# A change to a kernel

A Trainium2 kernel in Tile for eight cores. Each change is traced through the code before it is run; then its result is given, and at the end why.

## The inputs

From the reference program:

~~~python
D_MODEL = 1024
BATCH = 1
SEQ = 128
DEPTH = 2
DEC_BATCH = 1
DEC_SEQ = 512
PAST_LEN = 256
GRID_W = 64
MIX_WIDTH = D_MODEL
ATT_WIDTH = MIX_WIDTH // 2
CONV_WIDTH = MIX_WIDTH - ATT_WIDTH
N_ATT_HEADS = 4
V_HEAD_DIM = ATT_WIDTH // N_ATT_HEADS
QK_HEAD_DIM = V_HEAD_DIM // 2
N_CONV_GROUPS = 8
CONV_K = 3
ROPE_BASE = 10000.0
D_FF = 2816
N_EXPERTS = 8
TOP_K = 2
D_FF_EXPERT = 1408
N_DENSE = (DEPTH + 1) // 2
N_MOE = DEPTH // 2
N_MOD = 6
Q_BLOCK = 128
NORM_EPS = 1e-6
IN_COLS = 3 * ATT_WIDTH + 3 * CONV_WIDTH
kernel_name = 'hybrid_diffattn_shortconv_prefix_dit_step'
_drawn_inputs = setup_float32
def setup_float32(seed: int = 0) -> dict:
    key = jax.random.key(0)
    ks = jax.random.split(key, 21)
    f32 = jnp.float32
    def nrm(k, shape, s):
        return jax.random.normal(k, shape, f32) * s
    return {
        'x_prompt': nrm(ks[0], (BATCH, SEQ, D_MODEL), 1.0),
        'x_sample': nrm(ks[1], (DEC_BATCH, DEC_SEQ, D_MODEL), 1.0),
        'cache_k': nrm(ks[2], (DEC_BATCH, DEPTH, PAST_LEN, N_ATT_HEADS, 2, QK_HEAD_DIM), 1.0),
        'cache_v': nrm(ks[3], (DEC_BATCH, DEPTH, PAST_LEN, N_ATT_HEADS, V_HEAD_DIM), 1.0),
        'c': nrm(ks[4], (DEC_BATCH, D_MODEL), 1.0),
        'c_ctx': nrm(ks[5], (D_MODEL,), 1.0),
        'w_ada': nrm(ks[6], (DEPTH, D_MODEL, N_MOD * D_MODEL), 0.5 * D_MODEL ** -0.5),
        'b_ada': nrm(ks[7], (DEPTH, N_MOD * D_MODEL), 0.01),
        'norm_mix_g': 1.0 + nrm(ks[8], (DEPTH, D_MODEL), 0.02),
        'norm_ffn_g': 1.0 + nrm(ks[9], (DEPTH, D_MODEL), 0.02),
        'w_in': nrm(ks[10], (DEPTH, D_MODEL, IN_COLS), D_MODEL ** -0.5),
        'lambda_qk': nrm(ks[11], (DEPTH, 4, QK_HEAD_DIM), 0.1),
        'subln_g': 1.0 + nrm(ks[12], (DEPTH, V_HEAD_DIM), 0.02),
        'conv_w': nrm(ks[13], (DEPTH, CONV_K, CONV_WIDTH), CONV_K ** -0.5),
        'w_out': nrm(ks[14], (DEPTH, MIX_WIDTH, D_MODEL), MIX_WIDTH ** -0.5),
        'w_gu_dense': nrm(ks[15], (N_DENSE, D_MODEL, 2 * D_FF), D_MODEL ** -0.5),
        'w_down_dense': nrm(ks[16], (N_DENSE, D_FF, D_MODEL), D_FF ** -0.5),
        'w_router': nrm(ks[17], (N_MOE, D_MODEL, N_EXPERTS), D_MODEL ** -0.5),
        'w_gu_moe': nrm(ks[18], (N_MOE, N_EXPERTS, D_MODEL, 2 * D_FF_EXPERT), D_MODEL ** -0.5),
        'w_down_moe': nrm(ks[19], (N_MOE, N_EXPERTS, D_FF_EXPERT, D_MODEL), D_FF_EXPERT ** -0.5),
        'final_g': 1.0 + nrm(ks[20], (D_MODEL,), 0.02),
    }
def setup_float32(seed=0):
    import zlib
    import numpy as np
    out = dict(_drawn_inputs(seed))
    spreads = {}
    factors = {'norm_mix_g': 2.804,
     'norm_ffn_g': 3.576,
     'subln_g': 24.885,
     'final_g': 8.812,
     'cache_k': 8.0,
     'cache_v': 8.0}
    for name, (base, spread) in spreads.items():
        noise = np.random.default_rng([zlib.crc32(name.encode()), seed]).standard_normal(out[name].shape)
        drawn = base * np.exp(spread * noise) if base else spread * noise
        out[name] = __import__('jax').numpy.asarray(drawn.astype(out[name].dtype))
    for name, factor in factors.items():
        out[name] = (out[name] * factor).astype(out[name].dtype)
    return out
def setup_inputs():
    return {k: jnp.asarray(v).astype(jnp.bfloat16) for k, v in setup_float32(0).items()}
~~~

## The kernel

This version passes the check below. Parts that the changes do not touch are left out, as marked.

~~~python
import math
import numpy as np
import concourse.bass as bass
import concourse.tile as tile
from concourse import mybir
from concourse.libnrt import PhysicalAddress
from concourse.replica_groups import get_dma_mask_from_physical, logical_to_physical_core_id
AF = mybir.ActivationFunctionType
ALU = mybir.AluOpType
AX = mybir.AxisListType
BF = mybir.dt.bfloat16
F16 = mybir.dt.float16
F32 = mybir.dt.float32
I32 = mybir.dt.int32
GROUPS = [list(range(8))]
ALL = ("core_a", "core_b", "hbm")
EPS = 1e-6
CAP = 32
REST = 48
def input_shard_spec():
    return {
        "x_prompt": (None, ALL, None),
        "x_sample": (None, ALL, None),
        "c": (None, ALL),
        "c_ctx": (ALL,),
        "w_ada": (None, ALL, None),
        "w_down_dense": (None, ALL, None),
        "w_gu_moe": (None, ALL, None, None),
        "w_down_moe": (None, ALL, None, None),
    }
def _consts():
# ... lines 32 to 43 left out
    c16[:, 384:640] = np.tile(np.arange(1, 33), 8)[None, :]
    c16[:, 640:1024] = np.tile(np.arange(33, 81), 8)[None, :]
# ... lines 46 to 49 left out
    for d in range(64):
        ang[d] = (row if d < 32 else col) * freqs[d % 16]
    cs = np.zeros((128, 1024), np.float32)
    cs[0:64, 0:512] = np.cos(ang) * 0.125
# ... lines 54 to 57 left out
def kernel(tc, ins, outs):
    from contextlib import ExitStack
    es = ExitStack()
    with es:
        es.enter_context(tc.manual_schedule())
        _body(tc, ins, outs, es, ExitStack)
def _body(tc, ins, outs, es, ExitStack):
    nc = tc.nc
    V, S, T = nc.vector, nc.scalar, nc.tensor
    y_p, y_s, new_k, new_v = outs
    c16_np, cs_np = _consts()
    c16_d = nc.inline_tensor(c16_np, name="c16")
    cs_d = nc.inline_tensor(cs_np, name="cs")
    arena = es.enter_context(tc.sbuf_pool(name="arena", bufs=1))
    st = es.enter_context(tc.sbuf_pool(name="st", bufs=1))
    wk = es.enter_context(tc.sbuf_pool(name="wk", bufs=2))
    early = ExitStack()
    wp = early.enter_context(tc.sbuf_pool(name="wp", bufs=1))
    mx = early.enter_context(tc.sbuf_pool(name="mx", bufs=1))
    big = es.enter_context(tc.psum_pool(name="big", bufs=2))
    sml = [es.enter_context(tc.psum_pool(name=f"sml{i}", bufs=1)) for i in range(4)]
    turn = [0]
    def pair(dt=F32, n=1024):
        return big.tile([128, n], dt, name="pair", tag="pair")
    def sbank(dt=F32, n=512, i=None):
        if i is None:
            i = turn[0] % 4
        turn[0] = i + 1
        return sml[i].tile([128, n], dt, name="sbank", tag="sbank")
    dma = nc.sync.dma_start
    SYNC = mybir.DependencyInfo(mybir.DependencyClass.Sync, mybir.DependencyReason.DATA)
    flight = []
    gates = []
    lim = [2.6]
    def load(out, in_, slow=False):
        d = dma(out=out, in_=in_)
        n = 2
        for s in out.shape:
            n *= s
        t = n / (180e3 if slow else 330e3)
        for g in gates:
            tc.add_manual_dep(d.ins, g.ins.name, SYNC, reason="paced load")
        gates.clear()
        acc = t
        for e, et in reversed(flight):
            acc += et
            if acc > lim[0]:
                tc.add_manual_dep(d.ins, e.ins.name, SYNC, reason="paced load")
                break
        flight.append((d, t))
        return d
    c16 = st.tile([128, 1024], F16, name="c16t")
    crow = wp.tile([2, 128], BF, name="crow")
    dma(out=crow[0:1, :], in_=ins["c_ctx"][:].unsqueeze(0))
    dma(out=crow[1:2, :], in_=ins["c"][:, :])
    ada = arena.tile([128, 2, 6144], BF, name="ada", offset=0)
    load(ada[:, 0, 0:2048], ins["w_ada"][0, :, 0:2048])
    dma(out=c16[:, 0:128], in_=c16_d[:, 0:128])
    xr = arena.tile([80, 1024], BF, name="xr", offset=61440)
    vrow = wp.tile([34, 128], BF, name="vrow")
    brow = wp.tile([96, 128], BF, name="brow")
    adma = nc.scalar.dma_start
    S.preload_act_table_set("natural_log_exp_and_others")
    adma(out=xr[16:80, :], in_=ins["x_sample"][0])
    adma(out=xr[0:16, :], in_=ins["x_prompt"][0])
    pid = nc.sync.partition_id()
    hd = nc.sync.snap(pid // 2) if hasattr(nc.sync, "snap") else pid // 2
    win = [arena.tile([128, 8, 512], BF, name="win0", offset=24576), wp.tile([128, 8, 512], BF, name="win1")]
    ck = wp.tile([128, 2, 2, 64], BF, name="ck")
    cv = wp.tile([128, 2, 2, 128], BF, name="cv")
    def win_piece(l, j):
        src = ins["w_in"][l].rearrange("(k p) c -> p k c", p=128)
        if j < 6:
            o = (0, 512, 1024, 2048, 2560, 1536)[j]
            load(win[l][:, :, j * 64:(j + 1) * 64], src[:, :, bass.ds(pid * 64 + o, 64)], True)
        else:
            load(win[l][:, :, 384:512], src[:, :, bass.ds(hd * 128 + 1024, 128)], True)
    def load_ctx(l):
        load(ck[:, l], ins["cache_k"][0, l].rearrange("(t p) h s d -> p t (h s d)", p=128)[:, :, bass.ds(pid * 64, 64)], True)
        load(cv[:, l], ins["cache_v"][0, l].rearrange("(t p) h d -> p t (h d)", p=128)[:, :, bass.ds(hd * 128, 128)], True)
    cw_row = wp.tile([6, 64], BF, name="cw_row")
    dma(out=cw_row[:], in_=ins["conv_w"][:, :, :].rearrange("l j c -> (l j) c")[:, bass.ds(pid * 64, 64)])
    lq = wp.tile([128, 512], BF, name="lq")
    cs = wp.tile([128, 1024], F32, name="cst")
    lim[0] = 100.0
    win_piece(0, 0)
    def loads_first(gate):
        gates.append(gate)
        win_piece(0, 1)
        gates.append(gate)
        load(ck[:, 0], ins["cache_k"][0, 0].rearrange("(t p) h s d -> p t (h s d)", p=128)[:, :, bass.ds(pid * 64, 64)], True)
        for q in range(2):
            gates.append(gate)
            load(cs[:, q * 512:q * 512 + 512], cs_d[:, q * 512:q * 512 + 512])
    wr = st.tile([128, 8, 8], BF, name="wr")
    def loads_start(gate):
        dma(out=c16[:, 128:384], in_=c16_d[:, 128:384])
        lim[0] = 4.8
        gates.append(gate)
        win_piece(0, 3)
        win_piece(0, 4)
        win_piece(0, 6)
        load(cv[:, 0], ins["cache_v"][0, 0].rearrange("(t p) h d -> p t (h d)", p=128)[:, :, bass.ds(hd * 128, 128)], True)
        dma(out=lq[:], in_=ins["lambda_qk"][:, :, :].rearrange("l j d -> (l j d)").unsqueeze(0).to_broadcast([128, 512]))
        win_piece(0, 5)
        dma(out=c16[:, 384:1024], in_=c16_d[:, 384:1024])
        dma(out=wr[:], in_=ins["w_router"][0].rearrange("(k p) e -> p k e", p=128))
    wout = [arena.tile([128, 8, 1024], BF, name="wo0", offset=45056), wp.tile([128, 8, 1024], BF, name="wo1")]
    def load_wout(l):
        src = ins["w_out"][l].rearrange("(k p) c -> p k c", p=128)
        for q in (2, 3, 0, 1):
            load(wout[l][:, q * 2:q * 2 + 2, :], src[:, q * 2:q * 2 + 2, :])
    gu = wp.tile([128, 8, 704], BF, name="gu")
    wd = wp.tile([128, 3, 1024], BF, name="wd")
    def loads_mixer0(gate):
        gates.append(gate)
        for q in range(2):
            load(ada[:, 0, 2048 + q * 2048:4096 + q * 2048], ins["w_ada"][0, :, 2048 + q * 2048:4096 + q * 2048])
        load_wout(0)
        gsrc = ins["w_gu_dense"][0].rearrange("(k p) c -> p k c", p=128)
        load_gu(0, 2)
    def load_gu(q0, q1, gate=None):
        if gate:
            gates.append(gate)
        gsrc = ins["w_gu_dense"][0].rearrange("(k p) c -> p k c", p=128)
        for q in range(q0, q1):
            k = slice(q * 2, q * 2 + 2)
            load(gu[:, k, 0:352], gsrc[:, k, bass.ds(pid * 352, 352)])
            load(gu[:, k, 352:704], gsrc[:, k, bass.ds(pid * 352 + 2816, 352)])
    mg = []
    def loads_dense(gate):
        gates.append(gate)
        load(wd[:, 0:2, :], ins["w_down_dense"][0, 0:256, :].rearrange("(k p) c -> p k c", p=128))
        load(wd[0:96, 2, :], ins["w_down_dense"][0, 256:352, :])
        for q in range(3):
            load(ada[:, 1, q * 2048:2048 + q * 2048], ins["w_ada"][1, :, q * 2048:2048 + q * 2048])
        for j in (0, 1, 6, 3, 4, 5):
            win_piece(1, j)
        load_ctx(1)
        load_wout(1)
    def load_mg(k0, k1, gate):
        gates.append(gate)
        for k in range(k0, k1):
            t_ = arena.tile([128, 2816], BF, name=f"mg{k}", offset=k * 5632)
            load(t_[:, 0:1408], ins["w_gu_moe"][0, 0, k * 128:(k + 1) * 128, 0:1408])
            load(t_[:, 1408:2816], ins["w_gu_moe"][0, 0, k * 128:(k + 1) * 128, 1408:2816])
            mg.append(t_)
    mdh = []
    def load_md(gate):
        gates.append(gate)
        md = arena.tile([128, 11, 1024], BF, name="md", offset=45056)
        mdh.append(md)
        src = ins["w_down_moe"][0, 0].rearrange("(k p) c -> p k c", p=128)
        for a, b in ((0, 2), (2, 4), (4, 6), (6, 8), (8, 10), (10, 11)):
            load(md[:, a:b, :], src[:, a:b, :])
    id16 = c16[:, 0:128]
    perm16 = c16[:, 128:256]
    tri16 = c16[:, 256:384]
    idbf = st.tile([128, 128], BF, name="idbf")
    id2 = st.tile([2, 2], BF, name="id2")
    V.memset(id2[:, 0:1], 0.0)
    V.memset(id2[0:1, 0:1], 1.0)
    V.memset(id2[:, 1:2], 1.0)
    V.memset(id2[0:1, 1:2], 0.0)
    ones_bf = st.tile([128, 128], BF, name="ones_bf")
    V.memset(ones_bf[:], 1.0)
    ones16 = st.tile([128, 128], F16, name="ones16")
    V.memset(ones16[:], 1.0)
    epst = st.tile([128, 1], F32, name="epst")
    V.memset(epst[:], EPS)
    up = wp.tile([64, 2 + 128], F16, name="up")
    us = wp.tile([64, 2 + 512], F16, name="us")
    V.memset(up[:], 0.0)
    V.memset(us[:], 0.0)
    id32 = st.tile([128, 128], F32, name="id32")
    junk = st.tile([128, 512], F16, name="junk")
    V.memset(junk[:], 0.0)
    def warm(n):
        ps = sbank()
        for _ in range(n):
            T.matmul(ps[:], lhsT=junk[:, 0:128], rhs=junk[:], start=True, stop=True)
    ps = sbank(BF, 1024)
    T.transpose(ps[:, 0:2], crow[:], id2[:])
    cT = st.tile([128, 2], F32, name="cT")
    V.tensor_copy(out=cT[:], in_=ps[:, 0:2])
    sgm = st.tile([128, 2], F32, name="sgm")
    S.activation(out=sgm[:], in_=cT[:], func=AF.Exp, scale=-1.0)
    adma(out=brow[:], in_=ins["b_ada"][:, :].rearrange("l (t p) -> (l t) p", p=128))
    adma(out=vrow[0:16, :], in_=ins["norm_mix_g"][:, :].rearrange("l (t p) -> (l t) p", p=128))
    adma(out=vrow[16:32, :], in_=ins["norm_ffn_g"][:, :].rearrange("l (t p) -> (l t) p", p=128))
    adma(out=vrow[32:34, :], in_=ins["subln_g"][:, :])
    V.tensor_scalar(out=sgm[:], in0=sgm[:], scalar1=1.0, scalar2=None, op0=ALU.add)
    V.reciprocal(out=sgm[:], in_=sgm[:])
    sc16 = st.tile([128, 2], F16, name="sc16")
    V.tensor_tensor(out=sc16[:], in0=cT[:], in1=sgm[:], op=ALU.mult)
    V.tensor_copy(out=idbf[:], in_=id16)
    nc.gpsimd.tensor_copy(out=id32[:], in_=id16)
    modp = wp.tile([128, 192], F32, name="modp")
    modg = [arena.tile([128, 8, 32], F32, name="modg0", offset=63488),
            wp.tile([128, 8, 64], F32, name="modg1"), wp.tile([128, 8, 96], F32, name="modg2")]
    mods = st.tile([128, 96, 2], F32, name="mods")
    MR = ((0, 16), (16, 48), (48, 96))
    def exchange(dsts, srcs, patterns, kind="repeat", outs_=None):
        with tc.collective(replica_groups=GROUPS, shared_outs=outs_ or dsts, sems=len(dsts)) as cc:
            incs = [cc.remote_dma_broadcast_einops(d, s, remote_sem=cc.sems[i], **{kind: p})
                    for i, (d, s, p) in enumerate(zip(dsts, srcs, patterns))]
            for i, d in enumerate(dsts):
                cc.wait_inc(cc.sems[i], incs[i], acquire=[d])
    def mod_mms(i):
        t0, t1 = MR[i]
        ps = pair() if i == 1 else sbank()
        for t in range(t0, t1):
            l, tt = t // 48, t % 48
            T.matmul(ps[:, 2 * t:2 * t + 2], lhsT=ada[:, l, tt * 128:(tt + 1) * 128], rhs=sc16[:], start=True, stop=True)
        return ps
    def mod_copy(i, ps):
        t0, t1 = MR[i]
        return V.tensor_copy(out=modp[:, 2 * t0:2 * t1], in_=ps[:, 2 * t0:2 * t1])
    def mod_part(i):
        d = mod_copy(i, mod_mms(i))
        mod_send(i)
        return d
    def mod_send(i, cc=None):
        t0, t1 = MR[i]
        if cc is None:
            exchange([modg[i][:]], [modp[:, 2 * t0:2 * t1]], ["R p f -> S p R f"])
        else:
            inc = cc.remote_dma_broadcast_einops(modg[i][:], modp[:, 2 * t0:2 * t1], remote_sem=cc.sems[2], repeat="R p f -> S p R f")
            cc.wait_inc(cc.sems[2], inc, acquire=[modg[i][:]])
    def mod_fin(i):
        t0, t1 = MR[i]
        n = t1 - t0
        V.tensor_reduce(out=mods[:, t0:t1, :].rearrange("p t c -> p (t c)"),
                        in_=modg[i][:].rearrange("p r f -> p f r"), axis=AX.X, op=ALU.add)
        V.tensor_tensor(out=mods[:, t0:t1, :], in0=mods[:, t0:t1, :],
                        in1=bT[:, t0:t1].unsqueeze(2).to_broadcast([128, n, 2]), op=ALU.add)
    loads_first(mod_part(0))
    xT = st.tile([128, 8, 80], F32, name="xT")
    ps = pair(BF, 2048)
    for k in range(8):
        T.transpose(ps[:, k * 80:(k + 1) * 80], xr[:, k * 128:(k + 1) * 128], idbf[0:80, 0:80])
    T.transpose(ps[:, 1024:1024 + 34], vrow[:], idbf[0:34, 0:34])
    T.transpose(ps[:, 1152:1152 + 96], brow[:], idbf[0:96, 0:96])
    S.activation(out=xT[:].rearrange("p k t -> p (k t)"), in_=ps[:, 0:640], func=AF.Copy)
    vT = st.tile([128, 34], F32, name="vT")
    V.tensor_copy(out=vT[:], in_=ps[:, 1024:1058])
    bT = st.tile([128, 96], F32, name="bT")
    V.tensor_copy(out=bT[:], in_=ps[:, 1152:1248])
    A = st.tile([128, 4, 8, 5], F32, name="A")
    m5 = st.tile([128, 8, 8, 5], F32, name="m5")
    def bc(ap, n):
        sh = list(ap.shape)
        return ap.to_broadcast(sh[:-1] + [n])
    def make_A(i, l, m, goff):
        src = mods[:, l * 48 + m * 8:l * 48 + m * 8 + 8, :]
        gv = vT[:, goff:goff + 8].unsqueeze(2)
        for a_, b_, c_ in ((0, 1, 0), (1, 5, 1)):
            V.scalar_tensor_tensor(out=A[:, i, :, a_:b_], in0=bc(src[:, :, c_:c_ + 1], b_ - a_), scalar=1.0, in1=bc(gv, b_ - a_), op0=ALU.add, op1=ALU.mult)
    def make_m5(i, l, m):
        src = mods[:, l * 48 + m * 8:l * 48 + m * 8 + 8, :]
        for a_, b_, c_ in ((0, 1, 0), (1, 5, 1)):
            V.tensor_copy(out=m5[:, i, :, a_:b_], in_=bc(src[:, :, c_:c_ + 1], b_ - a_))
    def g5(ap):
        return ap.unsqueeze(3).to_broadcast([128, ap.shape[1], 5, 16])
    def t5(ap):
        return ap.rearrange("p k (g t) -> p k g t", g=5)
    def mod(l, m):
        return mods[:, l * 48 + m * 8:l * 48 + m * 8 + 8, :]
    CR = ((0, 16, 0), (16, 80, 1))
    sqt = {}
    def square_half(half):
        ms = slice(half * 4, half * 4 + 4)
        sq = wk.tile([128, 320], BF, name="sq", tag=f"sq{half}")
        S.activation(out=sq[:], in_=xT[:, ms, :].rearrange("p k t -> p (k t)"), func=AF.Square)
        sqt[half] = sq
    def rstd(parts, scale):
        ps = sbank()
        n = parts[0].shape[-1]
        for i, p in enumerate(parts):
            T.matmul(ps[:, 0:n], lhsT=ones_bf[:], rhs=p, start=(i == 0), stop=(i == len(parts) - 1))
        rs = wk.tile([128, 320], F32, name="rs", tag="rs")
        S.activation(out=rs[:, 0:n], in_=ps[:, 0:n], func=AF.Ln, scale=scale, bias=epst[:])
        S.activation(out=rs[:, 0:n], in_=rs[:, 0:n], func=AF.Exp, scale=-0.5)
        return rs
    def stat_parts():
        return [sqt[h][:, k * 80:(k + 1) * 80] for h in range(2) for k in range(4)]
    KP = (slice(0, 2), slice(2, 5), slice(5, 8))
    def norm_mod(i, B, after=None):
        xa = wk.tile([128, 8, 80], F32, name="xa", tag="xa")
        V.tensor_tensor(out=t5(xa[:]), in0=t5(xT[:]), in1=g5(A[:, i]), op=ALU.mult)
        rs = rstd(stat_parts(), 1.0 / 1024)
        h = wk.tile([128, 8, 80], F16, name="h", tag="h")
        last = None
        pieces = [(ms, V) for ms in KP] if i < 3 else [(slice(0, 3), V), (slice(3, 6), V), (slice(6, 8), nc.gpsimd)]
        for ms, E in pieces:
            n = ms.stop - ms.start
# ... lines 354 to 358 left out
    hA = st.tile([128, 5120], F16, name="hA")
    hsA = hA[:, 0:4096].rearrange("p (k f) -> p k f", k=8)
    hpA = hA[:, 4096:5120].rearrange("p (k f) -> p k f", k=8)
    def gather_h(h):
        hsv = hsA.rearrange("p k (r f) -> p k r f", r=8)
        hpv = hpA.rearrange("p k (r f) -> p k r f", r=8)
        pt = "R p k f -> S p k R f"
        exchange([hsv[:, k] for k in KP] + [hpv], [h[:, k, 16:80] for k in KP] + [h[:, :, 0:16]], [pt] * 4)
    def resid(half, mv, g):
        ms = slice(half * 4, half * 4 + 4)
        tm = wk.tile([128, 4, 80], F32, name="tm", tag="tm")
        V.tensor_tensor(out=t5(tm[:]), in0=t5(mv), in1=g5(m5[:, g, ms]), op=ALU.mult)
        eng = V if half else nc.gpsimd
        eng.tensor_tensor(out=xT[:, ms, :], in0=xT[:, ms, :], in1=tm[:], op=ALU.add)
    lam = st.tile([128, 2], F32, name="lam")
    gsub = st.tile([128, 2], F32, name="gsub")
    cwT = wp.tile([64, 6], F32, name="cwT")
    dg = wp.tile([64, 6, 64], F16, name="dg")
    kT = [wp.tile([64, 768], F16, name=f"kT{l}") for l in range(2)]
    LI = [0.8 - 0.6 * math.exp(-0.3 * l) for l in range(2)]
    def small_prep():
        ps = sbank(BF, 1024)
        T.transpose(ps[0:64, 512:518], cw_row[:], idbf[0:6, 0:6])
        for t in range(2):
            T.transpose(ps[0:64, t * 128:(t + 1) * 128], ck[:, 0, t, :], idbf[:])
        V.tensor_copy(out=kT[0][:, 0:256], in_=ps[0:64, 0:256])
        V.tensor_copy(out=cwT[:], in_=ps[0:64, 512:518])
        for j in range(6):
            V.tensor_scalar(out=dg[:, j, :], in0=c16[0:64, 0:64], scalar1=cwT[:, j:j + 1], scalar2=None, op0=ALU.mult)
    def lam_prep():
        P = nc.gpsimd
        lt = wp.tile([128, 4, 64], F32, name="lt")
        lqv = lq[:].rearrange("p (a two d) -> p a two d", two=2, d=64)
        P.tensor_tensor(out=lt[:], in0=lqv[:, :, 0, :], in1=lqv[:, :, 1, :], op=ALU.mult)
        le = st.tile([128, 4], F32, name="le")
# ... lines 394 to 402 left out
    def prep_k1():
        ps = sbank(BF, 1024)
        for t in range(2):
            T.transpose(ps[0:64, t * 128:(t + 1) * 128], ck[:, 1, t, :], idbf[:])
        V.tensor_copy(out=kT[1][:, 0:256], in_=ps[0:64, 0:256])
    kvo = st.tile([128, 2, 192], BF, name="kvo")
    convr = wp.tile([64, 8, 80], F16, name="convr")
    attr = wp.tile([128, 8, 80], F16, name="attr")
    def norm_rows(pe, z, n):
        V.reciprocal(out=z[:], in_=z[:])
        V.tensor_scalar(out=pe[:, 0:n], in0=pe[:, 0:n], scalar1=z[:], scalar2=None, op0=ALU.mult)
    def rows_T(pe, n, i):
        pt = sbank(F16, 1024, i)
        for j in range(n // 128):
            T.transpose(pt[:, j * 128:(j + 1) * 128], pe[:, j * 128:(j + 1) * 128], id16)
        return pt
    def mixer(l, h, hook=None, hook2=None, pre=None, mid=None):
        gather_h(h)
        outs_ = [attr[:], convr[:]] + ([modg[1][:]] if mid else [])
        with tc.collective(replica_groups=GROUPS, shared_outs=outs_, sems=3) as cc:
            mixer_body(l, cc, hook, hook2, pre, mid)
    def mixer_body(l, cc, hook, hook2, pre, mid):
        w = win[l]
        if pre:
            pre()
        warm(8)
        qks = sbank(i=0)
        def proj(dst, c0, n, src, ks=range(8)):
            mms = [T.matmul(dst, lhsT=w[:, k, c0:c0 + n], rhs=src[:, k, :], start=(k == 0), stop=(k == 7)) for k in ks]
            return mms[0]
        gx = sbank(i=1)
        for i, kp_ in enumerate(KP):
            ks = range(kp_.start, kp_.stop)
# ... lines 436 to 440 left out
        u1 = mx.tile([128, 512], F16, name="u1", tag="u1")
        u2 = mx.tile([128, 512], F16, name="u2", tag="u2")
        V.tensor_tensor(out=u1[:], in0=qks[:], in1=cs[:, 0:512], op=ALU.mult)
        V.tensor_tensor(out=u2[:], in0=qks[:], in1=cs[:, 512:1024], op=ALU.mult)
        ro = sbank(i=2)
        T.matmul(ro[:], lhsT=id16, rhs=u1[:], start=True, stop=False)
        T.matmul(ro[:], lhsT=perm16, rhs=u2[:], start=False, stop=True)
        proj(gx[:], 192, 128, hsA, range(3 if l else 0, 8))
        qs = mx.tile([64, 512], F16, name="qs", tag="qs")
        qp = mx.tile([64, 128], F16, name="qp", tag="qp")
        kp = mx.tile([64, 128], F16, name="kp", tag="kp")
        v16 = mx.tile([128, 640], F16, name="v16", tag="v16")
        xs = mx.tile([64, 640], F16, name="xs", tag="xs")
        S.activation(out=qs[:], in_=ro[0:64, :], func=AF.Copy)
        V.tensor_copy(out=kT[l][:, 256:768], in_=ro[64:128, :])
        def score(t):
            s1 = pair()
            T.matmul(s1[:, 0:512], lhsT=qs[:, t * 128:(t + 1) * 128], rhs=kT[l][:, 0:512], start=True, stop=True)
            T.matmul(s1[:, 512:768], lhsT=qs[:, t * 128:(t + 1) * 128], rhs=kT[l][:, 512:768], start=True, stop=True)
            return s1
        PT = mx.tile([128, 6, 512], F16, name="PT", tag="PT")
        PTp = mx.tile([128, 128], F16, name="PTp", tag="PTp")
        def put(eng, pt, t):
            dst, src = PT[:, :, t * 128:(t + 1) * 128], pt[:, 0:768].rearrange("p (j q) -> p j q", q=128)
            if eng is S:
                S.activation(out=dst, in_=src, func=AF.Copy)
            else:
                V.tensor_copy(out=dst, in_=src)
        def row_max(sc, n):
            nm = wk.tile([128, 1], F32, name="nm", tag="nm", bufs=4)
            V.tensor_reduce(out=nm[:], in_=sc, axis=AX.X, op=ALU.max, negate=True)
            return nm
        def row_exp(sc, nm, n):
            pe = mx.tile([128, 768], F16, name="pe", tag="pe", bufs=4)
            z = wk.tile([128, 1], F32, name="z", tag="z", bufs=4)
            S.activation(out=pe[:, 0:n], in_=sc, func=AF.Exp, bias=nm[:], accum_out=z[:])
            return pe, z
        vs_ = sbank(i=3)
        def vals(t):
            for k in range(8):
                T.matmul(vs_[:, t * 128:(t + 1) * 128], lhsT=hsA[:, k, t * 128:(t + 1) * 128], rhs=w[:, k, 384:512], start=(k == 0), stop=(k == 7))
# ... lines 482 to 484 left out
        s0, s1 = score(0), score(1)
        pr = sbank(i=0)
        proj(pr[:, 0:128], 0, 128, hpA)
        nm0 = row_max(s0[:, 0:768], 768)
        p2 = sbank(i=1)
        proj(p2[:, 0:128], 192, 128, hpA)
        proj(p2[0:64, 128:256], 320, 64, hpA)
        gbs = mx.tile([64, 640], F16, name="gbs", tag="gbs")
# ... lines 493 to 502 left out
        vals(1)
        T.matmul(pr[:, 384:512], lhsT=qp[:], rhs=kp[:], start=True, stop=True)
        nmp = row_max(pr[:, 384:512], 128)
        V.tensor_tensor(out=up[:, 1:129], in0=p2[0:64, 0:128], in1=xs[:, 512:640], op=ALU.mult)
# ... lines 507 to 519 left out
        for k in range(8):
            T.matmul(pr[:, 128:256], lhsT=hpA[:, k, :], rhs=w[:, k, 384:512], start=(k == 0), stop=(k == 7))
        T.matmul(pr[:, 256:320], lhsT=kp[:], rhs=c16[0:64, 0:64], start=True, stop=True)
        put(V, pt1, 1)
        S.activation(out=v16[:, 0:512], in_=vs_[:], func=AF.Copy)
# ... lines 525 to 534 left out
        V.tensor_copy(out=kvo[:, l, :], in_=pr[:, 128:320])
        po = [sbank(i=2), sbank(i=1)]
        def pv(t):
            op = po[t // 2][:, (t % 2) * 128:(t % 2) * 128 + 128]
            for j in range(6):
                lhs = cv[:, l, j, :] if j < 2 else v16[:, (j - 2) * 128:(j - 1) * 128]
                T.matmul(op, lhsT=lhs, rhs=PT[:, j, t * 128:(t + 1) * 128], start=(j == 0), stop=(j == 5))
        ato = mx.tile([128, 8, 80], F16, name="ato", tag="ato")
        pv(0)
        pv(1)
        T.matmul(po[0][:, 256:384], lhsT=v16[:, 512:640], rhs=PTp[:], start=True, stop=True)
        S.activation(out=ato[:, 0:4, 16:80], in_=po[0][:, 0:256].rearrange("p (r f) -> p r f", r=4), func=AF.Copy)
        S.activation(out=ato[:, :, 0:16], func=AF.Copy, in_=po[0][:, 256:384].rearrange("p (r f) -> p r f", r=8))
        pv(2)
        pv(3)
        V.tensor_copy(out=ato[:, 4:8, 16:80], in_=po[1][:, 0:256].rearrange("p (r f) -> p r f", r=4))
        gb = sbank(i=3)
        proj(gb[0:64, :], 320, 64, hsA)
        pcv = pair()
        cvo = mx.tile([64, 8, 80], F16, name="cvo", tag="cvo")
        o = mx.tile([128, 320], F32, name="o", tag="o")
        o16 = mx.tile([128, 320], F16, name="o16", tag="o16")
        conv2 = mx.tile([128, 4, 80], F16, name="conv2", tag="conv2")
        if True:
# ... lines 559 to 563 left out
            for q in range(2):
                oq = o[:, q * 160:(q + 1) * 160]
                od = V.scalar_tensor_tensor(out=oq.rearrange("p (h t) -> p h t", h=2), in0=attr[:, 4 * q + 1:4 * q + 4:2, :], scalar=lam[:, l:l + 1], in1=attr[:, 4 * q:4 * q + 3:2, :], op0=ALU.mult, op1=ALU.add)
                sq = wk.tile([128, 320], BF, name="sqo", tag=f"sq{q}")
                S.activation(out=sq[:, 0:160], in_=oq, func=AF.Square)
                sqs.append(sq)
            V.tensor_copy(out=gbs[:, 0:512], in_=gb[0:64, :])
            for j in range(3):
# ... lines 572 to 578 left out
            cc.wait_inc(cc.sems[1], i1, acquire=[convr[:]])
            warm(2)
            for q in range(2):
                V.scalar_tensor_tensor(out=o16[:, q * 160:(q + 1) * 160], in0=o[:, q * 160:(q + 1) * 160], scalar=gsub[:, l:l + 1], in1=r2s[q][:, 0:160], op0=ALU.mult, op1=ALU.mult)
# ... lines 583 to 587 left out
            if mid:
                mid[3]()
        warm(3)
        wo = wout[l]
        pw = [sbank(), sbank()]
        off = lambda m: (m % 4) * 80
        for hp in range(2):
            for m in range(8):
                for hh in (2 * hp, 2 * hp + 1):
                    T.matmul(pw[m // 4][:, off(m):off(m) + 80], lhsT=wo[:, hh, m * 128:(m + 1) * 128], rhs=o16[:, hh * 80:(hh + 1) * 80], start=(hh == 0 and m % 4 == 0), stop=False)
        for m in range(8):
            for r in range(4):
                T.matmul(pw[m // 4][:, off(m):off(m) + 80], lhsT=wo[:, 4 + r, m * 128:(m + 1) * 128], rhs=conv2[:, r, :], start=False, stop=(r == 3 and m % 4 == 3))
            if m % 4 == 3:
                half = m // 4
                resid(half, pw[half][:, 0:320].rearrange("p (m t) -> p m t", m=4), 2 + 4 * l)
                square_half(half)
    send = st.tile([128, 8, 8, 80], F16, name="send")
    recv = hA[:].rearrange("p (r m f) -> p r m f", r=8, m=8)
    def reduce_x():
        qs_ = [slice(0, 3), slice(3, 6), slice(6, 7), slice(7, 8)]
        exchange([recv[:, :, q, :] for q in qs_], [send[:, :, q, :] for q in qs_], ["R p S m f -> S p R m f"] * 4, kind="rearrange", outs_=[hA[:]])
        for i, q in enumerate(qs_):
            n = (q.stop - q.start) * 80
            ps = sbank()
            for r in range(8):
                T.matmul(ps[:, 0:n], lhsT=id16, rhs=recv[:, r, q, :].rearrange("p m f -> p (m f)"), start=(r == 0), stop=(r == 7))
# ... lines 615 to 619 left out
    def dense(h, hook, hooks2):
        gather_h(h)
        warm(8)
        S.preload_act_table_set("silu_and_others")
        act = wp.tile([128, 3, 640], F16, name="act")
        for j in range(3):
            n = 128 if j < 2 else 96
            gp, pp = pair(), sbank()
            order = [(q, c0, k) for p_ in KP for q, c0 in ((0, 0), (1, 352)) for k in range(p_.start, p_.stop)]
            if j:
                order.sort()
            for q, c0, k in order:
                if True:
                    mm_ = T.matmul(gp[0:n, q * 512:(q + 1) * 512], lhsT=gu[:, k, c0 + j * 128:c0 + j * 128 + n], rhs=hsA[:, k, :], start=(k == 0), stop=(k == 7))
                    mm = mm_ if q == 0 and k == 0 else mm
            for q, c0 in ((0, 0), (1, 352)):
                for k in range(8):
# ... lines 637 to 639 left out
            if j == 1:
                hooks2[0]()
            sg = wk.tile([128, 640], F16, name="sg", tag="sg")
            S.activation(out=sg[0:n, 0:512], in_=gp[0:n, 0:512], func=AF.Silu)
            S.activation(out=sg[0:n, 512:640], in_=pp[0:n, 0:128], func=AF.Silu)
            V.tensor_tensor(out=act[0:n, j, 0:512], in0=gp[0:n, 512:1024], in1=sg[0:n, 0:512], op=ALU.mult)
            V.tensor_tensor(out=act[0:n, j, 512:640], in0=pp[0:n, 128:256], in1=sg[0:n, 512:640], op=ALU.mult)
        S.preload_act_table_set("natural_log_exp_and_others")
        g = mod(0, 5)
        for m in range(8):
            sp = pair()
            for a, b in ((0, 512), (512, 640)):
                for j in range(3):
                    n = 128 if j < 2 else 96
                    T.matmul(sp[:, a:b], lhsT=wd[0:n, j, m * 128:(m + 1) * 128], rhs=act[0:n, j, a:b], start=(j == 0), stop=(j == 2))
            sv, pv_ = (x.rearrange("p (r f) -> p r f", r=8) for x in (sp[:, 0:512], sp[:, 512:640]))
            if m % 2 == 1:
                S.activation(out=send[:, :, m, 16:80], in_=sv, func=AF.Identity, scale=g[:, m, 1:2])
                S.activation(out=send[:, :, m, 0:16], in_=pv_, func=AF.Identity, scale=g[:, m, 0:1])
            else:
                V.tensor_scalar(out=send[:, :, m, 16:80], in0=sv, scalar1=g[:, m, 1:2], scalar2=None, op0=ALU.mult)
                V.tensor_scalar(out=send[:, :, m, 0:16], in0=pv_, scalar1=g[:, m, 0:1], scalar2=None, op0=ALU.mult)
                if m in (0, 2, 4):
                    hooks2[1 + m // 2]()
        reduce_x()
    def moe(h):
        early.close()
        late = es.enter_context(tc.sbuf_pool(name="late", bufs=1, reuse_waits="tile"))
        cnts = []
        kvall = late.tile([128, 8, 384], BF, name="kvall")
        def tail_io(mm):
            exchange([kvall[:]], [kvo[:].rearrange("p l f -> p (l f)")], ["R p f -> S p R f"])
            for l in range(2):
                dma(out=new_k[0, l].rearrange("t h s d -> t (h s) d"), in_=kvall[:, :, l * 192 + 128:l * 192 + 192])
                dma(out=new_v[0, l], in_=kvall[:, 0::2, l * 192:l * 192 + 128])
        warm(8)
        xrow = late.tile([80, 1024], F32, name="xrow")
        grow = late.tile([80, 1024], F16, name="grow")
        yr = late.tile([80, 1024], BF, name="yr")
        yA = late.tile([80, 8, 1024], BF, name="yA")
        rsA = late.tile([80, 8], F32, name="rsA")
        fgr = late.tile([80, 1024], BF, name="fgr")
        gT = late.tile([128, 8, 80], F16, name="gT")
        def to_rows(dst, src, dt, idn):
            ps = pair(dt, 1024 if dt is F32 else 2048)
            for k in range(8):
                T.transpose(ps[0:80, k * 128:(k + 1) * 128], src[:, k, :], idn)
            for q in range(2):
                S.activation(out=dst[:, q * 512:q * 512 + 512], in_=ps[0:80, q * 512:q * 512 + 512], func=AF.Copy)
        lp = sbank()
        rows = late.tile([80, 1024], F16, name="rows")
        for k in range(8):
            if k % 4 == 0:
                rp = sbank(F16, 1024)
            T.matmul(lp[0:80, 0:8], lhsT=h[:, k, :], rhs=wr[:, k, :], start=(k == 0), stop=(k == 7))
            T.transpose(rp[0:80, (k % 4) * 128:(k % 4) * 128 + 128], h[:, k, :], id16)
            if k % 4 == 3:
                S.activation(out=rows[:, k // 4 * 512:k // 4 * 512 + 512], in_=rp[0:80, 0:512], func=AF.Copy)
        lg = late.tile([80, 8], F32, name="lg")
        m8 = late.tile([80, 8], F32, name="m8")
        V.max(out=m8[:], in_=lp[0:80, 0:8])
        rt = late.tile([80, 8], F16, name="rt")
        V.tensor_scalar(out=rt[:], in0=lp[0:80, 0:8], scalar1=m8[:, 1:2], scalar2=None, op0=ALU.is_ge)
        pp = sbank()
        T.matmul(pp[0:80, 0:8], lhsT=tri16[0:80, 0:80], rhs=rt[:], start=True, stop=True)
        T.matmul(pp[:, 16:24], lhsT=ones16[0:80, :], rhs=rt[:], start=True, stop=True)
        warm(3)
        pos = late.tile([80, 8], F32, name="pos")
        V.scalar_tensor_tensor(out=pos[:], in0=pp[0:80, 0:8], scalar=1.0, in1=rt[:], op0=ALU.add, op1=ALU.mult)
        gates_ = late.tile([80, 8], F32, name="gates")
        cntm = late.tile([128, 8], F32, name="cntm")
        cnta = late.tile([128, 8, 8], F32, name="cnta")
        def gate_values():
            nm = late.tile([80, 1], F32, name="nm1")
            V.tensor_scalar(out=nm[:], in0=m8[:, 0:1], scalar1=-1.0, scalar2=None, op0=ALU.mult)
            ge = late.tile([80, 8], F32, name="ge")
            S.activation(out=ge[:], in_=lg[:], func=AF.Exp, bias=nm[:])
            V.tensor_tensor(out=ge[:], in0=ge[:], in1=rt[:], op=ALU.mult)
            gz = late.tile([80, 1], F32, name="gz")
            V.tensor_reduce(out=gz[:], in_=ge[:], axis=AX.X, op=ALU.add)
            V.reciprocal(out=gz[:], in_=gz[:])
            V.tensor_scalar(out=gates_[:], in0=ge[:], scalar1=gz[:], scalar2=None, op0=ALU.mult)
        def moe_pass(pool, base, cap, iota, first):
            n = cap * 8
            nt = n // 128
            per = 512 // n
            pos_ = pos
            sel = pool.tile([80, 8, cap], F16, name=f"sel{base}")
            V.tensor_tensor(out=sel[:], in0=iota.rearrange("p (e s) -> p e s", e=8), in1=pos_[:].unsqueeze(2).to_broadcast([80, 8, cap]), op=ALU.is_equal)
            if first:
                V.tensor_copy(out=cntm[:], in_=pp[:, 16:24])
                V.tensor_copy(out=lg[:], in_=lp[0:80, 0:8])
                for a_, b_, c_ in CR:
                    V.tensor_copy(out=gT[:, :, a_:b_], in_=bc(mod(1, 5)[:, :, c_:c_ + 1], b_ - a_))
                XS = pool.tile([128, 8, 8, cap], F16, name="XS")
                XR = pool.tile([128, 8, 8, cap], F16, name="XR")
            else:
                XS = send[:].rearrange("p a b c -> p (a b c)")[:, 0:64 * cap].rearrange("p (k e s) -> p k e s", k=8, e=8)
                XR = hA[:, 0:64 * cap].rearrange("p (k e s) -> p k e s", k=8, e=8)
            for q in range(4):
                for i in range(2):
                    k = q * 2 + i
                    if per == 1 or i == 0:
                        xp = sbank()
                    o = 0 if per == 1 else i * n
                    mm = T.matmul(xp[:, o:o + n], lhsT=rows[:, k * 128:(k + 1) * 128], rhs=sel[:].rearrange("p e s -> p (e s)"), start=True, stop=True)
                    if per == 1:
                        V.tensor_copy(out=XS[:, k].rearrange("p e s -> p (e s)"), in_=xp[:, o:o + n])
                if per > 1:
                    dst = XS[:, q * 2:q * 2 + 2].rearrange("p k e s -> p (k e s)")
                    if q % 2:
                        S.activation(out=dst, in_=xp[:, 0:512], func=AF.Copy)
                    else:
                        V.tensor_copy(out=dst, in_=xp[:, 0:512])
            if first:
                with tc.collective(replica_groups=GROUPS, shared_outs=[XR[:], cnta[:]], sems=5) as cc:
                    inc = [cc.remote_dma_broadcast_einops(XR[:, 2 * q:2 * q + 2], XS[:, 2 * q:2 * q + 2], remote_sem=cc.sems[q], rearrange="R p k S f -> S p k R f") for q in range(4)]
                    ic = cc.remote_dma_broadcast_einops(cnta[:], cntm[:], remote_sem=cc.sems[4], repeat="R p f -> S p R f")
                    for q in range(4):
                        cc.wait_inc(cc.sems[q], inc[q], acquire=[XR[:, 2 * q:2 * q + 2]])
                    cc.wait_inc(cc.sems[4], ic, acquire=[cnta[:]])
                gate_values()
                cmx = late.tile([1, 1], F32, name="cmx")
                V.tensor_reduce(out=cmx[:], in_=cnta[0:1].rearrange("p r e -> p (r e)"), axis=AX.X, op=ALU.max)
                cnt = late.tile([1, 1], I32, name="cnt")
# ... lines 765 to 768 left out
                pb = late.tile([128, 1], F16, name="probe")
                dma(out=fgr[:], in_=ins["final_g"][:].unsqueeze(0).to_broadcast([80, 1024]))
                load_md(V.tensor_copy(out=pb[:], in_=XR[:, 7, 7, cap - 1:cap]))
                cnts.append(cnt)
            else:
                exchange([XR], [XS], ["R p k S f -> S p k R f"], kind="rearrange")
            selg = pool.tile([80, nt, 8, 16], F16, name=f"selg{base}")
            for i in range(nt):
                V.tensor_tensor(out=selg[:, i], in0=sel[:, :, i * 16:(i + 1) * 16], in1=gates_[:].unsqueeze(2).to_broadcast([80, 8, 16]), op=ALU.mult)
            ac = pool.tile([128, 11, n], F16, name=f"ac{base}")
            for j0 in range(0, 11, per):
                js = range(j0, min(j0 + per, 11))
                gp = [sbank(), sbank()]
                for hb, c0 in ((0, 0), (1, 1408)):
                    for j in js:
# ... lines 784 to 786 left out
                if j0 == 0:
                    tp = sbank(F16, 1024)
                    for i in range(nt):
                        T.transpose(tp[:, i * 80:(i + 1) * 80], selg[:, i].rearrange("p e s -> p (e s)"), c16[0:80, 0:80])
                    G = pool.tile([128, nt, 80], F16, name=f"G{base}")
# ... lines 792 to 795 left out
                sg = wk.tile([128, 640], F16, name="sg", tag="sg")
# ... lines 797 to 799 left out
            YS = pool.tile([128, nt, 1024], F16, name=f"YS{base}")
            YR = pool.tile([128, nt, 1024], F16, name=f"YR{base}")
            cols = (slice(0, 256), slice(256, 544), slice(544, 832), slice(832, 1024))
            ssq = pool.tile([80, 4], F32, name=f"ssq{base}")
            def down(q):
                c = cols[q]
                w_ = c.stop - c.start
                for i in range(nt):
                    yp = sbank()
                    o = 0
                    for j in range(11):
                        T.matmul(yp[:, o:o + w_], lhsT=ac[:, j, i * 128:(i + 1) * 128], rhs=mdh[0][:, j, c], start=(j == 0), stop=(j == 10))
                    if i % 2 == 0:
                        V.tensor_copy(out=YS[:, i, c], in_=yp[:, o:o + w_])
                    else:
                        S.activation(out=YS[:, i, c], in_=yp[:, o:o + w_], func=AF.Copy)
            def scatter(q):
                c = cols[q]
                w_ = c.stop - c.start
                po = sbank()
                for i in range(nt):
                    T.matmul(po[0:80, 0:w_], lhsT=G[:, i, :], rhs=YR[:, i, c], start=(i == 0), stop=(i == nt - 1))
                tm = late.tile([80, 288], F32, name="tmr", tag="tmr", bufs=2)
                V.tensor_tensor(out=tm[:, 0:w_], in0=po[0:80, 0:w_], in1=grow[:, c], op=ALU.mult)
                V.tensor_tensor(out=xrow[:, c], in0=xrow[:, c], in1=tm[:, 0:w_], op=ALU.add)
                S.activation(out=tm[:, 0:w_], in_=xrow[:, c], func=AF.Square, accum_out=ssq[:, q:q + 1])
                V.tensor_tensor(out=yr[:, c], in0=xrow[:, c], in1=fgr[:, c], op=ALU.mult)
            sm = pool.tile([80, 2], F32, name=f"sm{base}")
            rsv = sm[:, 1:2]
            with tc.collective(replica_groups=GROUPS, shared_outs=[YR[:], yA[:], rsA[:]], sems=9) as cc:
                def ysend(q):
                    c = cols[q]
                    inc = cc.remote_dma_broadcast_einops(YR[:, :, c], YS[:, :, c], remote_sem=cc.sems[q], rearrange="R (S p) i f -> S (R p) i f")
                    cc.wait_inc(cc.sems[q], inc, acquire=[YR[:, :, c]])
                def xsend(q):
                    c = cols[q]
                    inc = cc.remote_dma_broadcast_einops(yA[:, :, c], yr[:, c], remote_sem=cc.sems[4 + q], repeat="R p f -> S p R f")
                    cc.wait_inc(cc.sems[4 + q], inc, acquire=[yA[:, :, c]])
# ... lines 838 to 858 left out
            for r in range(8):
                if r in (3, 6):
                    S.activation(out=yA[:, r], in_=yA[:, r], func=AF.Copy, scale=rsA[:, r:r + 1])
                else:
                    V.tensor_scalar(out=yA[:, r], in0=yA[:, r], scalar1=rsA[:, r:r + 1], scalar2=None, op0=ALU.mult)
            for r in (slice(0, 1), slice(1, 3), slice(3, 5), slice(5, 7), slice(7, 8)):
                dma(out=y_s[0].rearrange("(r p) d -> p r d", p=64)[:, r], in_=yA[16:80, r])
                dma(out=y_p[0].rearrange("(r p) d -> p r d", p=16)[:, r], in_=yA[0:16, r])
        moe_pass(late, 0, CAP, c16[0:80, 384:640], True)
        def rest():
            with tc.sbuf_pool(name="mc2", bufs=1) as mc2:
                S.preload_act_table_set("silu_and_others")
                moe_pass(mc2, CAP, REST, c16[0:80, 640:1024], False)
        return cnts[0], rest
    square_half(0)
# ... lines 874 to 879 left out
    def mod_mm():
        mps.append(mod_mms(1))
        lam_prep()
    def mod_cp(cc):
        S.activation(out=modp[:, 2 * MR[1][0]:2 * MR[1][1]], in_=mps[0][:, 2 * MR[1][0]:2 * MR[1][1]], func=AF.Copy)
        mod_send(1, cc)
    def mod_mid2():
        mod_fin(1)
    def mod_mid3():
        make_m5(2, 0, 2)
        make_A(1, 0, 4, 16)
        make_m5(1, 0, 3)
    mixer(0, h, loads_mixer0, lambda d: load_gu(2, 4, d), small_prep, (mod_mm, mod_cp, mod_mid2, mod_mid3))
    h = norm_mod(1, 1)
    def after_gu():
        mod_part(2)
    def after_down0():
        mod_fin(2)
    def after_down1():
        make_A(2, 1, 1, 8)
        make_m5(4, 1, 0)
        make_m5(5, 1, 3)
        make_m5(6, 1, 2)
        make_A(3, 1, 4, 24)
    dense(h, loads_dense, (after_gu, after_down0, after_down1, prep_k1))
    h = norm_mod(2, 4)
    def mixer1_loads(mm):
        load_mg(0, 6, mm)
# ... lines 908 to 914 left out
~~~

## The check

Each version is built for the chip and then run in the instruction-level simulator with its race detector on. The run must end, and the outputs must be finite and agree with the reference within bounds. A version can fail by a data race, a semaphore race, a deadlock, NaN or inf, wrong values, a read of memory that it has not written, or a refusal by the build. The simulator fills memory that was never written with NaN and refuses most reads of bytes that still belong to an earlier tile. Tile gives a tile its slot at its first write; tiles of one tag take their slots in the order in which the code first writes them, while other ready work may be reordered; a deadlock over slots is found when the kernel is built. The race detector takes semaphore waits and drains, with what follows from them, as order. Queue order serves between TensorE's matmuls and transposes, except in the row-tile case below; on another engine it does not order a compute instruction's write after an earlier compute instruction's read, whatever the distance. It also counts as data races, when nothing orders them, two engines on one PSUM bank and 32-partition quadrant, reads included; two matmuls from different row tiles of one tiling mode into one bank and quadrant; and two Pool instructions in which different Q7 cores both read or both write the same 16 partitions, the cores being counted from each operand's start partition. A wait on an engine's compute instruction covers its earlier compute instructions. Most reads of SBUF or PSUM bytes last written under another tensor's name are refused, padding included.

## Change 1, to the kernel above

~~~diff
--- before.py
+++ after.py
@@ -116,10 +116,13 @@
     xr = arena.tile([80, 1024], BF, name="xr", offset=61440)
     vrow = wp.tile([34, 128], BF, name="vrow")
     brow = wp.tile([96, 128], BF, name="brow")
-    adma = nc.scalar.dma_start
     S.preload_act_table_set("natural_log_exp_and_others")
-    adma(out=xr[16:80, :], in_=ins["x_sample"][0])
-    adma(out=xr[0:16, :], in_=ins["x_prompt"][0])
+    dma(out=xr[16:80, :], in_=ins["x_sample"][0])
+    dma(out=xr[0:16, :], in_=ins["x_prompt"][0])
+    dma(out=brow[:], in_=ins["b_ada"][:, :].rearrange("l (t p) -> (l t) p", p=128))
+    dma(out=vrow[0:16, :], in_=ins["norm_mix_g"][:, :].rearrange("l (t p) -> (l t) p", p=128))
+    dma(out=vrow[16:32, :], in_=ins["norm_ffn_g"][:, :].rearrange("l (t p) -> (l t) p", p=128))
+    dma(out=vrow[32:34, :], in_=ins["subln_g"][:, :])
     pid = nc.sync.partition_id()
     hd = nc.sync.snap(pid // 2) if hasattr(nc.sync, "snap") else pid // 2
     win = [arena.tile([128, 8, 512], BF, name="win0", offset=24576), wp.tile([128, 8, 512], BF, name="win1")]
@@ -139,9 +142,10 @@
     dma(out=cw_row[:], in_=ins["conv_w"][:, :, :].rearrange("l j c -> (l j) c")[:, bass.ds(pid * 64, 64)])
     lq = wp.tile([128, 512], BF, name="lq")
     cs = wp.tile([128, 1024], F32, name="cst")
-    lim[0] = 100.0
-    win_piece(0, 0)
     def loads_first(gate):
+        lim[0] = 100.0
+        gates.append(gate)
+        win_piece(0, 0)
         gates.append(gate)
         win_piece(0, 1)
         gates.append(gate)
@@ -232,20 +236,16 @@
     id32 = st.tile([128, 128], F32, name="id32")
     junk = st.tile([128, 512], F16, name="junk")
     V.memset(junk[:], 0.0)
-    def warm(n):
-        ps = sbank()
+    def warm(n, two=False):
+        ps = pair() if two else sbank()
         for _ in range(n):
-            T.matmul(ps[:], lhsT=junk[:, 0:128], rhs=junk[:], start=True, stop=True)
+            T.matmul(ps[:, 0:512], lhsT=junk[:, 0:128], rhs=junk[:], start=True, stop=True)
     ps = sbank(BF, 1024)
     T.transpose(ps[:, 0:2], crow[:], id2[:])
     cT = st.tile([128, 2], F32, name="cT")
     V.tensor_copy(out=cT[:], in_=ps[:, 0:2])
     sgm = st.tile([128, 2], F32, name="sgm")
     S.activation(out=sgm[:], in_=cT[:], func=AF.Exp, scale=-1.0)
-    adma(out=brow[:], in_=ins["b_ada"][:, :].rearrange("l (t p) -> (l t) p", p=128))
-    adma(out=vrow[0:16, :], in_=ins["norm_mix_g"][:, :].rearrange("l (t p) -> (l t) p", p=128))
-    adma(out=vrow[16:32, :], in_=ins["norm_ffn_g"][:, :].rearrange("l (t p) -> (l t) p", p=128))
-    adma(out=vrow[32:34, :], in_=ins["subln_g"][:, :])
     V.tensor_scalar(out=sgm[:], in0=sgm[:], scalar1=1.0, scalar2=None, op0=ALU.add)
     V.reciprocal(out=sgm[:], in_=sgm[:])
     sc16 = st.tile([128, 2], F16, name="sc16")
@@ -693,6 +693,8 @@
                 rp = sbank(F16, 1024)
             T.matmul(lp[0:80, 0:8], lhsT=h[:, k, :], rhs=wr[:, k, :], start=(k == 0), stop=(k == 7))
             T.transpose(rp[0:80, (k % 4) * 128:(k % 4) * 128 + 128], h[:, k, :], id16)
+            if k in (2, 5):
+                warm(1, True)
             if k % 4 == 3:
                 S.activation(out=rows[:, k // 4 * 512:k // 4 * 512 + 512], in_=rp[0:80, 0:512], func=AF.Copy)
         lg = late.tile([80, 8], F32, name="lg")
@@ -703,7 +705,7 @@
         pp = sbank()
         T.matmul(pp[0:80, 0:8], lhsT=tri16[0:80, 0:80], rhs=rt[:], start=True, stop=True)
         T.matmul(pp[:, 16:24], lhsT=ones16[0:80, :], rhs=rt[:], start=True, stop=True)
-        warm(3)
+        warm(3, True)
         pos = late.tile([80, 8], F32, name="pos")
         V.scalar_tensor_tensor(out=pos[:], in0=pp[0:80, 0:8], scalar=1.0, in1=rt[:], op0=ALU.add, op1=ALU.mult)
         gates_ = late.tile([80, 8], F32, name="gates")
~~~

### Trace

1. Hunks in order.
 - (a) `adma` goes; the two `xr` loads move from the scalar to the sync queue, and the `brow` load and three `vrow` loads join them, before `pid`.
 - (b) `win_piece(0, 0)` and `lim[0] = 100.0` move inside `loads_first`, with a `gates.append(gate)`.
 - (c) `warm(n, two=False)` may take a `pair` tile (tag "pair", 2 slots) and writes only `ps[:, 0:512]`; the later `adma` calls are removed.
 - (d) `moe`: `warm(1, True)` at k = 2 and k = 5.
 - (e) `moe`: `warm(3)` becomes `warm(3, True)`, so the `turn` rotation of the four single-bank pools advances one step less.

2. Hunk (a), names and bytes. `xr`, `vrow` and `brow` are allocated on the lines just above their new loads, and `dma = nc.sync.dma_start` is bound earlier. All printed uses of `adma` (two near `xr`, four near `sgm`) are gone; lines left out cannot be checked for another. `xr` is at arena offset 61440, 2048 bytes per partition, so 61440 to 63488. `ada` covers 2 × 6144 × 2 = 24576 bytes from 0, `win0` 24576 to 32768, `wo0` 45056 to 61440, `modg0` starts at 63488. Nothing written near that time overlaps. The partition pieces 16:80 and 0:16 of `xr`, and 0:16, 16:32, 32:34 of `vrow`, still cover 80 and 34 rows, all of what the transposes read.

3. Hunk (a), order. Does a reader rely on the scalar queue? The readers are `T.transpose(ps[:, k * 80:(k + 1) * 80], xr[...])`, `vrow[:]` and `brow[:]` on TensorE, another engine either way. These are tile accesses, so a wait on DMA completion is generated from the access history whichever engine issues. The Trainium skill's DMA page says that the issuing engine does not select separate DMA hardware and that only the full completion increment proves landing; no line assumed otherwise. None of the moved loads casts or transposes (BF to BF), so the sync queue is legal for them. `brow` formerly came after the `sgm` Exp in program order but had no data tie to it.

4. Could the six loads block the sync queue ahead of something they depend on? Earlier entries there are the two `crow` loads, the `ada` load and `c16[:, 0:128]`. None waits on compute: `flight` is empty and `gates` is empty for the first `load`. The six write fresh memory. No cycle can start here.

5. Hunk (b). `loads_first(mod_part(0))` passes `d`, the `V.tensor_copy` into `modp`. Now the first `load` consumes one gate and clears the list, then `gates.append(gate)` precedes `win_piece(0, 1)` as before. Is the gate reachable without piece 0? `mod_copy` needs `mod_mms(0)`, which reads `ada[:, 0, 0:2048]` (tt 0 to 15, 16 × 128 = 2048 columns) and `sc16`, which comes from `crow`. Neither reads `win`. So the dependence runs one way.

6. Does anything read `win[0][:, :, 0:64]` before it is loaded? Printed readers of `win` sit in `mixer_body`, called by `mixer(0, ...)`, later in the program than `loads_first`. The load is still emitted ahead of them, so a read-after-write wait exists. `pid`, used in `bass.ds(pid * 64 + o, 64)`, is set earlier.

7. Pacing. Does moving `lim[0]` alter any `load` between? Between the old place and `loads_first` the printed code calls `load` only inside function bodies not yet called; the one executed `load` (`ada`) precedes both places with an empty `flight`. After the move `flight` reads ada, piece 0, piece 1, cache_k, cs, cs: the same order as before. With 100.0 no extra dependency arises: ada is 524288/330e3 ≈ 1.6 units and the others are small. `loads_start` sets 4.8 afterwards.

8. Hunk (c), default path. `ps = sbank()` gives [128, 512] F32, so `ps[:, 0:512]` is the whole tile that was written before. On the `two` path `pair()` is [128, 1024] F32, two banks, and columns 0 to 511 lie exactly in its first bank. One matmul writes 512 F32, one bank, which is legal. PSUM total: 2 × 2 + 4 × 1 = 8 banks, unchanged.

9. Hunk (d), the open accumulation in `lp`. `lp[0:80, 0:8]` accumulates over k = 0..7. The warm matmul at k = 2 has `start=True`; would it clear `lp`'s bits? By the Trainium skill's PSUM page a first matmul clears its own 2 KiB bank over the quadrants written. The warm bank belongs to `big`, `lp` and `rp` to `sml`; two live tiles never share a bank. So the k = 3 and k = 6 additions still add.

10. Slots of tag "pair" in `moe`. At k = 2 one slot is taken, at k = 5 the other, in `warm(3, True)` the first again. No one reads the warm tiles, so each is released by its own matmuls. Earlier holders are pairs such as `pcv` or `dense`'s `gp` and `sp`, whose printed readers precede in program order. Is a pair live across these calls? From `lp = sbank()` to `warm(3, True)` the lines are printed whole and take none; `to_rows` keeps its `ps` local, read by its own activations. Every slot wait therefore points to earlier instructions. Reads by ScalarE or VectorE of the old pair tile are covered by its release, so no bank collision opens.

11. Hunk (e), rotation. Let `warm(8)` use bank t. Then `lp` t+1, `rp` t+2, second `rp` t+3, `pp` t. Formerly `warm(3)` took t+1, waiting for `lp`'s last read. Now the first `xp` takes t+1. Does `lp`'s last read come later than `xp`? In `moe_pass`, `V.tensor_copy(out=lg[:], in_=lp[0:80, 0:8])` stands before the `for q in range(4)` loop and needs only `lp`. With cap 32, n = 256, per = 2: `xp` is taken at k = 0, 2, 4, 6 as t+1, t+2, t+3, t. The t+2 and t+3 `rp` tiles are read by ScalarE copies into `rows`, earlier. The last lands on `pp`'s bank; its readers `pos` and the `cntm` copy are also earlier. No cycle.

12. Later takers shift by one. `gp` takes two, `tp` one more, within four distinct pools; `yp` and `po` are short-lived singles. The four pools are alike and printed `moe` code names no explicit `i`, so the shift only relabels banks. Some `moe_pass` lines are left out and stay undecided.

13. New matmul operands: `junk` is F16 in pool `st`, memset once, never freed by `early.close()`. Contents are zeros, finite; the warm output goes nowhere.

14. Weighing: the riskiest new access is the first `xp` matmul entering `lp`'s bank, closed by the `lg` copy emitted before that loop; next is the warm matmul inside the open `lp` group, closed by the separate `big` bank. No fault was met in the printed lines; the forecast is that the check will be passed.

Verdict before the run: it passes the check (chance of passing: 90 in 100).

### Result

The version passed the check.

## Why change 1 passed

A near version deadlocked:

~~~text
concourse.bass_interp.DeadlockException: Deadlock detected!
Tile sbank_1614 (needed by I-1615, InstMatmult from kernel.py::242) is waiting for a slot of tag 'sbank' (without tag= or offset=, a tile's tag is its name) of pool 'sml0' (bufs=1); all of that tag's slots are held by sbank_1595.
If the tiles on a line above must be live at the same time, raise bufs= for their tag or give some of them another tag.
Core 0, ins I-1616, InstMatmult from kernel.py::694 deadlocked waiting for instruction I-1615, InstMatmult from kernel.py::242 to start in instruction I-1616
[cut]
~~~

From that version to this one:

~~~diff
--- before.py
+++ after.py
@@ -237,8 +237,8 @@
     junk = st.tile([128, 512], F16, name="junk")
     V.memset(junk[:], 0.0)
-    def warm(n):
-        ps = sbank()
+    def warm(n, two=False):
+        ps = pair() if two else sbank()
         for _ in range(n):
-            T.matmul(ps[:], lhsT=junk[:, 0:128], rhs=junk[:], start=True, stop=True)
+            T.matmul(ps[:, 0:512], lhsT=junk[:, 0:128], rhs=junk[:], start=True, stop=True)
     ps = sbank(BF, 1024)
     T.transpose(ps[:, 0:2], crow[:], id2[:])
@@ -695,5 +695,5 @@
             T.transpose(rp[0:80, (k % 4) * 128:(k % 4) * 128 + 128], h[:, k, :], id16)
             if k in (2, 5):
-                warm(1)
+                warm(1, True)
             if k % 4 == 3:
                 S.activation(out=rows[:, k // 4 * 512:k // 4 * 512 + 512], in_=rp[0:80, 0:512], func=AF.Copy)
@@ -706,5 +706,5 @@
         T.matmul(pp[0:80, 0:8], lhsT=tri16[0:80, 0:80], rhs=rt[:], start=True, stop=True)
         T.matmul(pp[:, 16:24], lhsT=ones16[0:80, :], rhs=rt[:], start=True, stop=True)
-        warm(3)
+        warm(3, True)
         pos = late.tile([80, 8], F32, name="pos")
         V.scalar_tensor_tensor(out=pos[:], in0=pp[0:80, 0:8], scalar=1.0, in1=rt[:], op0=ALU.add, op1=ALU.mult)
~~~

The place that could most easily have broken is the filler matmul placed inside the open `lp` accumulation. `sbank()` walks four pools of one slot each. Suppose `warm(8)` takes pool t. Then `lp` takes t+1 and the first `rp` takes t+2.

In the near version `warm(1)` at k = 2 takes t+3, the second `rp` at k = 4 takes t, and `warm(1)` at k = 5 takes t+1 again, which is `lp`'s pool. `lp` cannot be released, because its matmuls for k = 6 and 7 and its Vector reads are still to come. Those matmuls stand behind the filler on TensorE, so each waits for the other.

The message fits: I-1615, the `warm` matmul, needs a slot in 'sml0', held by sbank_1595. The near diff's hunk at line 695 begins with the transpose, so line 694 is the `lp` matmul. Of the two fillers only the one at k = 5 comes back to `lp`'s pool, so sbank_1595 is `lp` and I-1616, its matmul for k = 6, waits for I-1615 to start. That makes t+1 pool 0.

Here `ps = pair() if two else sbank()` with `warm(1, True)` takes the filler from the two-slot `pair` tag and leaves `turn` alone. Nothing between `lp = sbank()` and those calls holds a pair needing a later instruction. The rule, from the code and the message: where the order of the queue is fixed as written, as by `tc.manual_schedule()` here, a one-slot tag cannot be taken again while its holder's remaining accesses come after the taker on the same queue.

On a chip. No chip run of this version is shown, and a pass in the simulator leaves that open.

The trace in hindsight. The forecast was right. Steps 10 and 11 decided it: the fillers take `pair` slots whose earlier holders need no later instruction, and the four `sbank` takers from `lp` on (t+1, t+2, t+3, t) come back to t+1 only at the first `xp`, whose wait is closed by `V.tensor_copy(out=lg[:], in_=lp[0:80, 0:8])`. Step 9 excluded a cleared partial sum but not a slot cycle; that was left to step 10. The trace did not work out that an `sbank` filler at k = 5 would land on `lp`, which the near run shows. Steps 2 and 12 left doubts about lines left out (other uses of `adma`, later tiles in `moe_pass`); the pass settles these for the simulator.

To carry over. When a filler matmul that takes a tile is put inside an open accumulation, count the rotation of one-slot pools from the accumulator's tile to its last read, and check that the filler does not come back to that pool before then.
